# A change to a kernel

A Trainium2 kernel in raw Bass. Each change is traced through the code before it is run; then its result is given, and at the end why.

## The inputs

From the reference program:

~~~python
D_MODEL = 1024
BATCH = 1
SEQ = 256
DEPTH = 2
N_A = DEPTH // 2
PLE_DIM = 256
NORM_EPS = 1e-6
L2_EPS = 1e-6
GDN_QK_HEADS = 8
GDN_V_HEADS = 16
GDN_HEAD_DIM = 128
GDN_CONV = 4
GDN_CHUNK = 64
GDN_QK_W = GDN_QK_HEADS * GDN_HEAD_DIM
GDN_V_W = GDN_V_HEADS * GDN_HEAD_DIM
GDN_CONV_W = 2 * GDN_QK_W + GDN_V_W
GDN_IN_W = GDN_CONV_W + GDN_V_W + 2 * GDN_V_HEADS
NSA_HEADS = 16
NSA_GROUPS = 4
NSA_HEAD_DIM = 64
NSA_REP = NSA_HEADS // NSA_GROUPS
CMP_BLOCK = 32
CMP_STRIDE = 16
CMP_HIDDEN = 256
SEL_BLOCK = 64
SEL_TOPK = 16
WINDOW = 512
Q_BLOCK = 128
FORCED_SCORE = 1e4
NSA_Q_W = NSA_HEADS * NSA_HEAD_DIM
NSA_QG_W = NSA_Q_W + 3 * NSA_HEADS
NSA_KV_W = 6 * NSA_GROUPS * NSA_HEAD_DIM
FFN_HIDDEN = ((8 * D_MODEL + 3 * 256 - 1) // (3 * 256)) * 256
kernel_name = "yoco_gdn_nsa_hybrid"
_drawn_inputs = setup_inputs
def setup_inputs(seed: int = 0) -> dict:
    key = jax.random.key(seed)
    ks = jax.random.split(key, 24)
    f32 = jnp.float32
    n_b = DEPTH - N_A
    def nrm(k, shape, fan_in):
        return jax.random.normal(k, shape, f32) * (fan_in ** -0.5)
    def gain(k, shape):
        return 1.0 + 0.05 * jax.random.normal(k, shape, f32)
    dt = jnp.exp(jax.random.uniform(ks[10], (N_A, GDN_V_HEADS), f32, math.log(1e-3), math.log(1e-1)))
    return {
        "x": jax.random.normal(ks[0], (BATCH, SEQ, D_MODEL), f32),
        "p": jax.random.normal(ks[1], (DEPTH, BATCH, SEQ, PLE_DIM), f32),
        "mix_pre_norm": gain(ks[2], (DEPTH, D_MODEL)),
        "mix_post_norm": gain(ks[3], (DEPTH, D_MODEL)),
        "ffn_pre_norm": gain(ks[4], (DEPTH, D_MODEL)),
        "ffn_post_norm": gain(ks[5], (DEPTH, D_MODEL)),
        "gdn_w_in": nrm(ks[6], (N_A, D_MODEL, GDN_IN_W), D_MODEL),
        "gdn_conv_w": nrm(ks[7], (N_A, GDN_CONV, GDN_CONV_W), GDN_CONV),
        "gdn_a_log": jnp.log(jax.random.uniform(ks[8], (N_A, GDN_V_HEADS), f32, 1.0, 16.0)),
        "gdn_dt_bias": dt + jnp.log(-jnp.expm1(-dt)),
        "gdn_o_norm": gain(ks[9], (N_A, GDN_HEAD_DIM)),
        "gdn_w_out": nrm(ks[11], (N_A, GDN_V_W, D_MODEL), GDN_V_W),
        "kv_norm": gain(ks[12], (D_MODEL,)),
        "kv_w": nrm(ks[13], (D_MODEL, NSA_KV_W), D_MODEL),
        "cmp_pos": 0.1 * jax.random.normal(ks[14], (2, CMP_BLOCK, NSA_HEAD_DIM), f32),
        "cmp_w1": nrm(ks[15], (2, CMP_BLOCK * NSA_HEAD_DIM, CMP_HIDDEN), CMP_BLOCK * NSA_HEAD_DIM),
        "cmp_w2": nrm(ks[16], (2, CMP_HIDDEN, NSA_HEAD_DIM), CMP_HIDDEN),
        "nsa_w_qg": nrm(ks[17], (n_b, D_MODEL, NSA_QG_W), D_MODEL),
        "nsa_w_o": nrm(ks[18], (n_b, NSA_Q_W, D_MODEL), NSA_Q_W),
        "ffn_w_in": nrm(ks[19], (DEPTH, D_MODEL, 2 * FFN_HIDDEN), D_MODEL),
        "ffn_w_out": nrm(ks[20], (DEPTH, FFN_HIDDEN, D_MODEL), FFN_HIDDEN),
        "ple_w_in": nrm(ks[21], (DEPTH, PLE_DIM, D_MODEL), PLE_DIM),
        "ple_w_gate": nrm(ks[22], (DEPTH, D_MODEL, D_MODEL), D_MODEL),
    }
def setup_inputs(seed=0):
    import zlib
    import numpy as np
    out = dict(_drawn_inputs(seed))
    spreads = {}
    factors = {}
    for name, (base, spread) in spreads.items():
        noise = np.random.default_rng([zlib.crc32(name.encode()), seed]).standard_normal(out[name].shape)
        drawn = base * np.exp(spread * noise) if base else spread * noise
        out[name] = __import__('jax').numpy.asarray(drawn.astype(out[name].dtype))
    for name, factor in factors.items():
        out[name] = (out[name] * factor).astype(out[name].dtype)
    return out
~~~

## The kernel

This version passes the check below. Parts that the changes do not touch are left out, as marked.

~~~python
from contextlib import ExitStack
import concourse.bass as bass
from concourse import mybir
P = 128
T = 256
TT = T // P
DM = 1024
KD = DM // P
HK, HV, HD = 8, 16, 128
CONVW = (2 * HK + HV) * HD
FFN = 2816
KF = FFN // P
# ... lines 13 to 16 left out
UW = 256
# ... lines 18 to 29 left out
STAGES = [("qkv", 8), ("z", 4), ("gout", 4), ("fin0", 11), ("fout0", 6), ("pin0", 1), ("gate0", 2),
          ("kv", 3), ("q", 2), ("wo", 2), ("fin1", 11), ("fout1", 6), ("pin1", 1), ("gate1", 2)]
PAIRS = {s[0]: s[1] for s in STAGES}
U0 = {}
_u = 0
for _n, _p in STAGES:
    U0[_n] = _u
# ... lines 37 to 41 left out
RING_OFF = 160
FLIPPED = ("gate0", "kv", "q", "wo", "fin1", "fout1", "pin1")
def place(stage, q):
    if stage.startswith("pin"):
        return 1 if stage in FLIPPED else 0
    return 1 - q if stage in FLIPPED else q
# ... lines 48 to 53 left out
def build(nc, x, p, mix_pre_norm, mix_post_norm, ffn_pre_norm, ffn_post_norm, gdn_w_in, gdn_conv_w, gdn_a_log,
          gdn_dt_bias, gdn_o_norm, gdn_w_out, kv_norm, kv_w, cmp_pos, cmp_w1, cmp_w2, nsa_w_qg, nsa_w_o,
          ffn_w_in, ffn_w_out, ple_w_in, ple_w_gate, out):
    with ExitStack() as ctx:
# ... lines 58 to 61 left out
        raw = sb("w_raw", [P, 2, 8 * UW])
        whi = sb("w_hi", [P, 2, 8 * UW], F32R)
        wlo = sb("w_lo", [P, 2, 8 * UW], F32R)
# ... lines 65 to 191 left out
                if len(shape) > 1 else v
        def over(ap, axis, n):
            shape = list(ap.shape)
            shape.insert(axis, n)
            return ap.unsqueeze(axis).to_broadcast(shape)
        def gain(col, k):
            return vecs[:, col + k:col + k + 1]
        MIXPRE, MIXPOST, FFNPRE, FFNPOST, KVN, ONORM, POS = (0, 8), (16, 24), (32, 40), (48, 56), 64, 72, 96
        landed = [sem("landed0"), sem("landed1")]
        ring = landed + [sem(f"ring{i}") for i in range(2, RING)]
        S = {}
        for name in ("wt_act wt_dve hi_done lo_done hi_first lo_first unit_done x_in x_in1 w_first vec0_in vec_in small_in gain_in "
                     "cst_pool cst_dve mixg_ps mixg_sb xn_act xn_dve xt_ps h_ready "
                     "h_sq sq_ready root_done rpost_done xhi_done xlo_done vec_ps vec_sb pre_root rcol_done rb_ps rpre_done "
                     "res_ps res_sb ss_b fin_ps tr_ps ht_ps g_ps ple_m kv_ps v_sb kv_sb q_sb tk_ps tk_sb ba_ps ba_dve ba_act "
                     "tap_done conv_dve conv_extra conv_done silu_done l2_sq sum_ps sum_sb sumt_ps l2_dve l2_root cum_ps cum_act cum_dve "
                     "gtri_done kq_ps dA_ps dA_ex dQ_ps dQ_ex eq_ps eq_ex a_sb qk_sb qdec_sb kt_ps ktok_sb vt_ps bv_sb w_init "
                     "y_ps y_sb t_ps t_sb ap_sb wp_sb zq_hi zq_lo hi_half wq_hi mk_dve p0_act mx0_dve z_ps w_upd u_ps vn_sb fv_sb s_ps s_sb ks_ps r1_sb o_ps o_sb o_sq on_dve on_root on_rec ot_sb "
                     "ot_ps ohi_done olo_done zs_sb "
                     "sg_done hid_done fhi_done flo_done pt_ps phi_done plo_done sgm_done "
                     "ablk_act ablk_dve pts_act w1_in hid_ps hb_sb hid_sb kc_ps kc_sb "
                     "gt_ps gt_dve gt_done cs_ps cs_dve cs_act pct_ps pct_sb fx_dve "
                     "sc_ps mx_dve p_act rl_dve pw_dve ptr_ps av_ps ahi alo out_st").split():
            S[name] = sem(name)
        def block_copies(copy, v, done):
            for par in range(2):
                for e in range(2):
                    src = ckv[64 * e:64 * e + 64, v].rearrange("p t (n c r) -> p c t n r", c=8, r=2)[:, :, :, :, par]
                    dst = ablk[64 * par:64 * par + 64, v, :, 0:60].rearrange("p c (t e n) -> p c t e n", t=2, e=2)
                    for half in range(2):
                        for t in range(2):
                            last = copy(dst[:, 8 * half:8 * half + 8, t, e, :], src[:, :, t, half:half + NC], *cargs(v))
                        last.then_inc(done, 1)
# ... lines 225 to 230 stand in the diff
            return ap.rearrange("p h (m e b) -> p h m e b", e=2, b=b)[:, :, :, 0, :]
        def o_low(head):
            j, n = divmod(head, 4)
            return 2 * j + n if n < 2 else HK + 2 * j + n - 2
        def ring_raw(u):
            s = u % RING
            return raw[:, s, :] if s < 2 else gdn[:, 2048 * (s - 2):2048 * (s - 1)]
        def ring_count(u):
            return 32 * (u // RING) + (16 if u % RING == 0 else 32)
        block = ctx.enter_context(nc.Block())
        win = gdn_w_in[0].rearrange("(k p) n -> p k n", p=P)
        wout = gdn_w_out[0].rearrange("(k p) n -> p k n", p=P)
        fin = [ffn_w_in[i].rearrange("(k p) (s n) -> p k s n", p=P, s=2) for i in range(2)]
        fout = [ffn_w_out[i].rearrange("(k p) n -> p k n", p=P) for i in range(2)]
        pin = [ple_w_in[i].rearrange("(k p) n -> p k n", p=P) for i in range(2)]
        pgt = [ple_w_gate[i].rearrange("(k p) n -> p k n", p=P) for i in range(2)]
        wkv = kv_w.rearrange("(k p) n -> p k n", p=P)
        wvv = kv_w.rearrange("(k p) (s n) -> p k s n", p=P, s=3)
        wqg = nsa_w_qg[0].rearrange("(k p) n -> p k n", p=P)
        wwo = nsa_w_o[0].rearrange("(k p) n -> p k n", p=P)
        def source(stage, i, q):
            cols = bass.ds(i * (2 * UW) + q * UW, UW)
            if stage == "qkv":
                return win[:, :, cols]
            return wqg[:, :, cols]
        def wide_source(stage, u):
            if stage == "z":
                return win[:, 4 * (u % 2):4 * (u % 2) + 4, CONVW + (u // 2) * NW:CONVW + (u // 2 + 1) * NW]
            if stage == "gout":
                return wout[:, 4 * (u % 4):4 * (u % 4) + 4, (u // 4) * NW:(u // 4 + 1) * NW]
            if stage[:4] == "fout":
                k = sum(FOUT_K[:u % 6])
                return fout[int(stage[4])][:, k:k + FOUT_K[u % 6], (u // 6) * NW:(u // 6 + 1) * NW]
            w = wwo if stage == "wo" else pgt[int(stage[4])]
# ... lines 265 to 268 left out
        def _(sp):
            def halves(q, dst, src, n):
                for e in range(2):
                    part = slice(0, n // 2) if e == 0 else slice(n // 2, n)
                    sp.dma_start(dst[:, part, :], src[:, part, :]).then_inc(landed[q], 16)
            def pairs(q, src):
                dst = raw[:, q, :].rearrange("p (k s n) -> p k s n", s=2, n=UW)
                for e in range(2):
                    sp.dma_start(dst[:, :, e, :], src[:, :, e, :]).then_inc(landed[q], 16)
            def load(stage, i, q):
                halves(q, raw[:, q, :].rearrange("p (k n) -> p k n", n=UW), source(stage, i, q), KD)
            def load_wide(stage, u):
                n = unit_width(stage, u)
                if stage.startswith("pin"):
                    halves(u, raw[:, u, 0:n].rearrange("p (k n) -> p k n", n=NW),
                           pin[int(stage[3])][:, u, :].rearrange("p (c n) -> p c n", n=NW), 2)
                    return
                halves(u % 2, raw[:, u % 2, 0:n].rearrange("p (k n) -> p k n", n=NW), wide_source(stage, u), n // NW)
            def load_fin(layer, i, q):
                pairs(q, fin[layer][:, 4 * q:4 * q + 4, :, bass.ds(i * UW, UW)])
            def load_kv(u):
# ... lines 290 to 292 left out
                halves(u % 2, raw[:, u % 2, :].rearrange("p (k n) -> p k n", n=UW), kv_source(u), KD)
            sp.dma_start(h[:, 0, :], x[0, 0:P, :]).then_inc(S["x_in"], 16)
            sp.dma_start(h[:, 1, :], x[0, P:T, :]).then_inc(S["x_in1"], 16)
            first = raw[:, 0, :].rearrange("p (k n) -> p k n", n=UW)
            sp.dma_start(first[:, 0:4, :], source("qkv", 0, 0)[:, 0:4, :]).then_inc(S["w_first"], 16)
            sp.dma_start(first[:, 4:8, :], source("qkv", 0, 0)[:, 4:8, :]).then_inc(landed[0], 16)
            for u in range(1, 2 * PAIRS["qkv"]):
                if u >= RING:
                    sp.wait_ge(S["lo_done"], u - RING + 1)
                dst, src = ring_raw(u).rearrange("p (k n) -> p k n", n=UW), source("qkv", u // 2, u % 2)
                for part in (slice(0, 4), slice(4, 8)):
                    sp.dma_start(dst[:, part, :], src[:, part, :]).then_inc(ring[u % RING], 16)
            def stream(stage):
                for u in range(2 * PAIRS[stage]):
                    sp.wait_ge(S["lo_done"], U0[stage] + u - 1)
                    load_wide(stage, u)
            def ffn_weights(layer):
                with sp.Fori(0, PAIRS["fin0"]) as i:
                    for q in range(2):
                        sp.wait_ge(S["lo_done"], i * 2 + (U0[f"fin{layer}"] + q - 1))
# ... lines 313 to 318 left out
            for u in range(6):
                sp.wait_ge(S["lo_done"], U0["kv"] + u - 1)
                load_kv(u)
            for i in range(PAIRS["q"]):
                for q in range(2):
                    sp.wait_ge(S["lo_done"], U0["q"] + 2 * i + q - 1)
                    load("q", i, q)
            stream("wo")
# ... lines 327 to 334 left out
        def _(pool):
            g = nc.gpsimd
            def small_transfers():
                pool.wait_ge(landed[0], 16)
                pool.wait_ge(landed[1], 32)
# ... lines 340 to 349 left out
                for n, row in ((0, mix_post_norm[0]), (1, ffn_post_norm[0])):
                    pool.dma_start(pgain[:, n, :], row.partition_broadcast(P)).then_inc(S["gain_in"], 16)
            n = [0]
            def sel(dst, src, op, fill, base, pattern, cm):
                if n[0]:
                    pool.wait_ge(S["cst_pool"], n[0])
                g.affine_select(out=dst, in_=src, compare_op=op, fill=fill, base=base, pattern=pattern,
                                channel_multiplier=cm).then_inc(S["cst_pool"], 1)
                n[0] += 1
            pool.wait_ge(S["cst_dve"], 2)
            sel(ident[:, :], ident[:, :], ALU.not_equal, 1.0, 0, [[-1, P]], 1)
            pool.wait_ge(S["cst_dve"], N_DCST)
            sel(tri_le[:, :], ones[:, :], ALU.is_ge, 0.0, 0, [[1, P]], -1)
            sel(tri_gt[:, :], ones[:, :], ALU.is_gt, 0.0, 0, [[-1, P]], 1)
            sel(identb[:, :], ident[:, :], ALU.is_ge, 0.0, 0, [[0, P]], 0)
            sel(causb[:, :], causb[:, :], ALU.is_ge, NEG, 0, [[-1, P]], 1)
            sel(cmask[:, :, :], cmask[:, :, :], ALU.is_ge, NEG, -31, [[P, TT], [-16, NC]], 1)
            for v in range(1, LV):
                b = 1 << v
                m = masks[:, v, :].rearrange("p (m b) -> p m b", b=b)
                sel(m, m, ALU.is_ge, 0.0, 0, [[-b, P // b], [0, b]], 1)
                sel(m, m, ALU.is_ge, 0.0, b - 1, [[b, P // b], [0, b]], -1)
            for base in (0, -P):
                sel(even0[:, :], even0[:, :], ALU.not_equal, 1.0, base, [[-1, P]], 2)
            sel(rmask[:, :], rmask[:, :], ALU.is_ge, 0.0, 0, [[-NC, NR]], 1)
            sel(rmask[:, :], rmask[:, :], ALU.is_ge, 0.0, NC - 1, [[NC, NR]], -1)
            assert n[0] == N_CST
            small_transfers()
            w1 = cmp_w1.rearrange("v (c p) n -> p v c n", p=P)
            for part in range(8):
                pool.wait_ge(S["unit_done"], U0["fin0"] + 2 * part + 2)
                pool.dma_start(pw1[:, part // 4, 4 * (part % 4):4 * (part % 4) + 4, :],
                               w1[:, part // 4, 4 * (part % 4):4 * (part % 4) + 4, :]).then_inc(S["w1_in"], 16)
# ... lines 383 to 388 stand in the diff
            def transpose(o, i):
                return nc.tensor.transpose(o, i, ident[:, :])
            def unit_products(q, b, xh, xl, tile, k, start, stop):
                o, col = bank(b, 2, T)[:, tile, :], k * UW + tile * P
                mm(o, whi[:, q, col:col + P], xh(k), start=start, stop=False, skip_group_check=True)
                mm(o, whi[:, q, col:col + P], xl(k), start=False, stop=False, skip_group_check=True)
                return mm(o, wlo[:, q, col:col + P], xh(k), start=False, stop=stop, skip_group_check=True)
            def stage_unit(name, q, xh, xl, i, b):
                pe.wait_ge(S["lo_done"], i * 2 + (U0[name] + q + 1))
                for tile in range(2):
                    for k in range(KD):
                        last = unit_products(place(name, q), b, xh, xl, tile, k, k == 0, k == KD - 1)
                last.then_inc(S["unit_done"], 1)
            def token_products(q, n, b, xs, a, kk, k0, first, end):
                hi, lo = xs(k0 + kk, a)
                o, w_h, w_l = bank(b, NW), whi[:, q, kk * NW:(kk + 1) * NW], wlo[:, q, kk * NW:(kk + 1) * NW]
                mm(o, hi, w_h, start=first and kk == 0, stop=False, skip_group_check=True)
                mm(o, hi, w_l, start=False, stop=False, skip_group_check=True)
                return mm(o, lo, w_h, start=False, stop=end and kk == n - 1, skip_group_check=True)
            def unit_by_k(q, n, banks, xs, k0, first, end, ready=None):
                for kk in range(n):
                    if ready:
                        ready(k0 + kk)
                    for a in range(TT):
                        last = token_products(q, n, banks[a], xs, a, kk, k0, first, end)
                last.then_inc(S["unit_done"], 1)
            def unit_by_token(q, n, banks, xs, k0, first, end, first_done=None, ready=None, between=None):
                for a in range(TT):
                    for kk in range(n):
                        if ready:
                            ready(k0 + kk, a)
                        last = token_products(q, n, banks[a], xs, a, kk, k0, first, end)
                    if a == 0:
# ... lines 422 to 425 left out
                last.then_inc(S["unit_done"], 1)
# ... lines 427 to 434 left out
            def token(a):
                return slice(a * P, (a + 1) * P)
# ... lines 437 to 450 left out
            def post_stage(name, ks, banks, xs, ready=None, after_first=None):
                per = len(ks)
                for c in range(2):
                    for u in range(per):
                        pe.wait_ge(S["lo_done"], U0[name] + c * per + u + 1)
                        k0 = sum(ks[:u])
                        if u < per - 1:
                            unit_by_k(place(name, u % 2), ks[u], banks[c], xs, k0, u == 0, False, ready if c == 0 else None)
                        else:
                            unit_by_token(place(name, u % 2), ks[u], banks[c], xs, k0, u == 0, True, "res_ps",
# ... lines 461 to 463 left out
            def logit_rows(c0, n, b, hi_k, lo_k):
                o, cols = ps[0:n, b, 0:T], slice(c0, c0 + n)
# ... lines 466 to 500 left out
            for k in range(KD):
# ... lines 502 to 504 left out
                if k == 4:
                    pe.wait_ge(S["lo_done"], 1)
                for tile in range(2):
                    last = unit_products(0, QKV_BANKS[0], x_hi, x_lo, tile, k, k == 0 and tile == 0, k == KD - 1)
            last.then_inc(S["unit_done"], 1)
# ... lines 510 to 541 left out
            def delta(j):
# ... lines 543 to 569 left out
                def y_products(v, c):
# ... lines 571 to 577 left out
                    for n in range(2):
                        pair = slice(2 * n, 2 * n + 2)
# ... lines 580 to 603 left out
                def z_part(part):
                    q, kk = divmod(part, 4)
                    if kk < 3:
                        pe.wait_ge(S["zq_lo"], 3 * (2 * j + q) + kk + 1)
                    else:
                        pe.wait_ge(S["lo_done"], U0["z"] + 2 * j + q + 1)
# ... lines 610 to 613 left out
                    if kk == 3:
                        last.then_inc(S["unit_done"], 1)
# ... lines 616 to 697 left out
            def ffn_and_ple(layer):
# ... lines 699 to 710 left out
                def block_(i, par, before=None):
                    banks = (2 * par, 2 * par + 1)
                    pe.wait_ge(S["lo_done"], i * 2 + (U0[fin_] + 1))
                    unit_by_k(place(fin_, 0), 4, banks, x_tok, 0, True, False)
                    if before:
                        before()
                    pe.wait_ge(S["lo_done"], i * 2 + (U0[fin_] + 2))
                    unit_by_token(place(fin_, 1), 4, banks, x_tok, 4, False, True, "fin_ps")
# ... lines 719 to 723 left out
                pe.wait_ge(S["lo_done"], U0[fin_] + 1)
                unit_by_token(place(fin_, 0), 4, (0, 1), x_tok, 0, True, False, None, first_operand)
                pe.wait_ge(S["lo_done"], U0[fin_] + 2)
                unit_by_token(place(fin_, 1), 4, (0, 1), x_tok, 4, False, True, "fin_ps",
# ... lines 728 to 746 left out
                for u in range(2):
                    pe.wait_ge(S["lo_done"], U0[pin_] + u + 1)
                    for c in range(2):
                        for a in range(TT):
                            o, s, col = bank(4 + 2 * c + a, NW), place(pin_, u), u * DM + c * NW
                            mm(o, phl[:, u, token(a)], whi[:, s, col:col + NW], start=u == 0, stop=False, skip_group_check=True)
                            mm(o, phl[:, u, token(a)], wlo[:, s, col:col + NW], start=False, stop=False, skip_group_check=True)
                            last = mm(o, phl[:, 2 + u, token(a)], whi[:, s, col:col + NW], start=False, stop=u == 1,
                                      skip_group_check=True)
                    last.then_inc(S["unit_done"], 1)
                    turned_rows(u, hb + 4, gate_spot)
                g0 = x0 + 16
                for c in range(2):
                    for u in range(2):
                        pe.wait_ge(S["lo_done"], U0[gate_] + 2 * c + u + 1)
                        if u == 0:
                            pe.wait_ge(S["xlo_done"], g0 + (2, 4)[c])
                        unit_by_token(place(gate_, u), 4, ((2, 3), (0, 1))[c], x_tok, 4 * u, u == 0, u == 1, "g_ps" if u else None,
# ... lines 765 to 774 left out
            pe.wait_ge(S["lo_done"], U0["kv"] + 1)
            unit_by_token(place("kv", 0), 4, (2, 3), big_tok8, 0, True, False, None,
                          lambda k, a: pe.wait_ge(S["xlo_done"], 28 + k + 1), lambda: shared_turned(1))
            pe.wait_ge(S["lo_done"], U0["kv"] + 2)
            unit_by_token(place("kv", 1), 4, (2, 3), big_tok8, 4, False, True, "kv_ps",
# ... lines 780 to 825 left out
            halves = (slice(0, 64), slice(64, 128))
# ... lines 827 to 911 left out
            post_stage("wo", (4, 4), ((4, 5), (2, 3)), big_tok8, lambda k: pe.wait_ge(S["alo"], k + 1),
# ... lines 913 to 915 left out
        def _(act):
# ... lines 917 to 921 left out
            def split(stage, q, i=0):
                u = i * 2 + (U0[stage] + q)
# ... lines 924 to 926 left out
                else:
                    act.wait_ge(landed[q], i * 32 + (16 * U0[stage] + 16 + 16 * q - RING_OFF))
                if stage.startswith("pin"):
                    act.wait_ge(S["unit_done"], U0[stage] - 1)
                elif stage.startswith("gate") and q == 0 and isinstance(i, int) and i == 0:
                    act.wait_ge(S["unit_done"], U0[stage] - 2)
                elif not isinstance(u, int) or u >= 2:
                    act.wait_ge(S["unit_done"], u - 1)
                c0 = DM * q if stage.startswith("pin") else 0
                A(whi[:, place(stage, q), c0:c0 + n], ring_raw(u) if stage == "qkv" else raw[:, q, 0:n],
                  ACT.Copy).then_inc(S["hi_done"], 1)
            def split_halves(stage, q):
                act.wait_ge(landed[q], 16 * U0[stage] + 16 + 16 * q - RING_OFF)
                act.wait_ge(S["unit_done"], U0[stage] + q - 1)
                for part, done in ((slice(0, 2 * NW), "hi_half"), (slice(2 * NW, 4 * NW), "hi_done")):
                    A(whi[:, place(stage, q), part], raw[:, q, part], ACT.Copy).then_inc(S[done], 1)
# ... lines 943 to 958 left out
            def x_item(n, dst, src, scale=None):
                if n >= 2:
                    act.wait_ge(S["xlo_done"], n - 1)
                if scale is None:
                    A(dst, src, ACT.Copy).then_inc(S["xhi_done"], 1)
                else:
                    A(dst, src, ACT.Copy, scale=scale).then_inc(S["xhi_done"], 1)
# ... lines 966 to 970 left out
            def squares_of_y(n, name, banks, c, a):
                if a == 0:
                    act.wait_ge(S["res_ps"], 2 * n + c + 1)
                else:
                    act.wait_ge(S["unit_done"], U0[name] + PAIRS[name] * (c + 1))
# ... lines 976 to 1004 left out
            A(xn[:, 0, :], h[:, 0, :], ACT.Copy, scale=rcol[:, 0:1]).then_inc(S["xn_act"], 1)
            act.wait_ge(S["mixg_sb"], 1)
            for k in range(KD):
                act.wait_ge(S["xt_ps"], k + 1)
                A(xhi[:, k, :], bank((k + 1) % 8, T), ACT.Copy, scale=mixg[:, k:k + 1]).then_inc(S["xhi_done"], 1)
                if k == 1:
                    act.wait_ge(S["w_first"], 16)
                    A(whi[:, 0, 0:4 * UW], raw[:, 0, 0:4 * UW], ACT.Copy).then_inc(S["hi_first"], 1)
                if k == 3:
                    act.wait_ge(landed[0], 16)
                    A(whi[:, 0, 4 * UW:], raw[:, 0, 4 * UW:], ACT.Copy).then_inc(S["hi_done"], 1)
            split("qkv", 1)
            table(ACT.Silu)
            def taps(u):
                act.wait_ge(S["unit_done"], u + 1)
# ... lines 1020 to 1023 left out
                for n in range(2):
                    A(acc[:, u % 4, n, :], bank(QKV_BANKS[u % 4], 2, T)[:, n, :], ACT.Copy,
# ... lines 1026 to 1032 left out
            for u in range(14):
# ... lines 1034 to 1037 left out
                if u == 3:
                    act.wait_ge(S["small_in"], 16 * 9)
                    A(wtok[:, 0, :, 0:2 * HV], wba, ACT.Copy).then_inc(S["wt_act"], 1)
                    A(wtok[:, 0, :, 2 * HV:], wgt, ACT.Copy).then_inc(S["wt_act"], 1)
# ... lines 1042 to 1047 left out
            def quarter(u, part):
                q = u % 2
                if part == 0:
                    act.wait_ge(landed[q], 16 * (u - q) + 16 + 16 * q - RING_OFF)
                    act.wait_ge(S["unit_done"], u - 1)
                c4 = slice(part * 512, (part + 1) * 512)
                A(whi[:, q, c4], raw[:, q, c4], ACT.Copy).then_inc(S["hi_done" if part == 3 else "zq_hi"], 1)
            def z_quarter(m):
                if m < 32:
                    quarter(U0["z"] + m // 4, m % 4)
# ... lines 1058 to 1064 left out
            def delta(j):
                def turned(v, c):
                    act.wait_ge(S["t_ps"], 12 * j + 2 * (v - 1) + c + 1)
                    A(TTp[:, c], bank((5, 1)[c], 2, P), ACT.Copy).then_inc(S["t_sb"], 1)
                def w_packed(v, c):
                    act.wait_ge(S["w_upd"], 14 * j + 2 * (v - 1) + c + 1)
                    act.wait_ge(S["w_init"], 2 * j + c + 1)
                    A(Wp[:, c].rearrange("p n (h i) -> p (n h) i", i=64).rearrange("p h (m b) -> p h m b", b=1 << v),
                      even(W[:, c], 1 << v), ACT.Copy).then_inc(S["wp_sb"], 1)
                def a_packed(v):
# ... lines 1075 to 1078 left out
                    A(Ap[:, v % 2].rearrange("p h (m b) -> p h m b", b=1 << v),
                      even(dA.rearrange("p c h i -> p (c h) i"), 1 << v), ACT.Copy).then_inc(S["ap_sb"], 1)
                if j:
                    act.wait_ge(S["u_ps"], 2 * j)
                for c in range(2):
                    A(even(W[:, c], 1), even(over(ident[:, :], 1, 4), 1), ACT.Copy).then_inc(S["w_init"], 1)
# ... lines 1085 to 1091 left out
                A(ktok, bank(5, 2, 2, P), ACT.Copy).then_inc(S["ktok_sb"], 1)
# ... lines 1093 to 1109 left out
                A(Ss, bank(2, 4, P), ACT.Copy).then_inc(S["s_sb"], 1)
# ... lines 1111 to 1115 left out
                act.wait_ge(S["unit_done"], U0["z"] + 2 * j + 2)
# ... lines 1117 to 1128 left out
                else:
                    for part in range(4):
                        quarter(U0["gout"], part)
# ... lines 1132 to 1136 left out
            def o_out(c, j):
# ... lines 1138 to 1140 left out
                A(osb[:, c], bank((1, 3)[c], 4, P), ACT.Copy).then_inc(S["o_sb"], 1)
# ... lines 1142 to 1148 left out
            def o_split_hi_part(j, banks):
                for half in range(2):
                    act.wait_ge(S["ot_ps"], 2 * j + half + 1)
                    A(osplit[:, 2 * HK + 4 * j + 2 * half:2 * HK + 4 * j + 2 * half + 2, :], bank(banks[half], 2, T), ACT.Copy,
# ... lines 1153 to 1161 left out
            def ffn_and_ple(layer):
# ... lines 1163 to 1169 left out
                def silu_part(i, par, a):
                    if a == 0:
                        act.wait_ge(S["fin_ps"], i + (blocks + 1))
                    else:
                        act.wait_ge(S["unit_done"], i * 2 + (U0[fin_] + 2))
                    A(sil[:, par, a, :], bank(2 * par + a, 2, T)[:, 0, :], ACT.Silu,
                      scale=rcol[:, a:a + 1]).then_inc(S["sg_done"], 1)
                def hidden_hi(i, par):
                    act.wait_ge(S["tr_ps"], i + (blocks + 1))
                    A(big[:, bass.ds(i * 2, 2), :], bank(4 + par, 2, T), ACT.Copy).then_inc(S["fhi_done"], 1)
# ... lines 1180 to 1199 left out
                def extra(u):
                    if u == 2:
                        hidden_hi(10, 0)
                    if u == 3:
                        act.wait_ge(S["pt_ps"], layer + 1)
                        A(phl[:, 0:2, :], bank(6, 2, T), ACT.Copy).then_inc(S["phi_done"], 1)
# ... lines 1206 to 1214 left out
                def sigmoid(c, a):
                    if a == 0:
                        act.wait_ge(S["g_ps"], 2 * layer + c + 1)
                    else:
                        act.wait_ge(S["unit_done"], U0[gate_] + 2 * c + 2)
# ... lines 1220 to 1243 left out
            A(vtk[:, 0], bank(2, 2, T), ACT.Copy, scale=rcol[:, 0:1]).then_inc(S["v_sb"], 1)
            split("kv", 1, 1)
            A(vtk[:, 1], bank(3, 2, T), ACT.Copy, scale=rcol[:, 1:2]).then_inc(S["v_sb"], 1)
            act.wait_ge(S["rb_ps"], 1)
            A(rpre[:, :], bank(1, T), ACT.Copy).then_inc(S["rpre_done"], 1)
            A(rq, bank(1, T), ACT.Copy, scale=ND ** -0.5).then_inc(S["rpre_done"], 1)
# ... lines 1250 to 1262 left out
            split("q", 0, 1)
            split("q", 1, 1)
            act.wait_ge(S["gt_dve"], 2)
            A(gates[:, :, :], gates[:, :, :], ACT.Sigmoid).then_inc(S["gt_done"], 1)
            table(ACT.Exp)
            def cmp_exp(hf):
                act.wait_ge(S["cs_dve"], 9 * hf + 4)
                A(cs[:, hf], cs[:, hf], ACT.Exp).then_inc(S["cs_act"], 1)
            def cmp_copy(hf, b):
                act.wait_ge(S["pct_ps"], hf + 1)
                A(pct[0:60, 2 * hf:2 * hf + 2, :], ps[0:60, b, 0:512].rearrange("p (a b) -> p a b", a=2),
                  ACT.Copy).then_inc(S["pct_sb"], 1)
            def exps(p):
                for e in range(2):
                    i, s1, s0 = 2 * (p % 2) + e, bank(2 + 2 * e, 2, T), bank(3 + 2 * e, 2, P)
                    act.wait_ge(S["mx0_dve"], 2 * p + e + 1)
                    if p >= 2:
                        act.wait_ge(S["ptr_ps"], 4 * p + 2 * e - 6)
                    for b in range(2):
                        last = A(pr0[:, p % 2, e, b, :], s0[:, b, :], ACT.Exp, bias=hst[:, i, 1, b:b + 1],
                                 accum_out=hst[:, i, 2, b:b + 1])
                    last.then_inc(S["p0_act"], 1)
                    act.wait_ge(S["mx_dve"], 2 * p + e + 1)
                    for b in range(2):
                        last = A(pr1[:, p % 2, e, b, :], s1[:, b, :], ACT.Exp, bias=hst[:, i, 1, 2 + b:3 + b],
                                 accum_out=hst[:, i, 2, 2 + b:3 + b])
                    last.then_inc(S["p_act"], 1)
            def turned(p, e):
                if p >= 2:
                    act.wait_ge(S["av_ps"], p - 1)
                for b in range(2):
                    act.wait_ge(S["ptr_ps"], 4 * p + 2 * e + b + 1)
                    A(pts[:, p % 2, e, b], bank(6 + b, 3, P), ACT.Copy).then_inc(S["pts_act"], 1)
# ... lines 1296 to 1308 stand in the diff
            turned(0, 1)
            exps(1)
            cmp_copy(0, 0)
            for p in range(1, 8):
# ... lines 1313 to 1320 stand in the diff
                if p == 3:
                    cmp_copy(1, 7)
                if p < 7:
                    exps(p + 1)
                if p == 1:
                    cmp_exp(1)
            out_hi(7)
            post(2, "wo", ((4, 5), (2, 3)), "fin1")
            ffn_and_ple(1)
        @block.vector
        def _(dve):
            V = nc.vector
            stt = V.scalar_tensor_tensor
# ... lines 1334 to 1346 stand in the diff
                s = place(stage, q)
                last = V.tensor_tensor(wlo[:, s, cols], raw[:, q, cols], whi[:, s, cols], ALU.subtract)
                if part:
                    last.then_inc(S["lo_done"], 1)
            for t, v in ((rows, 0.0), (ident[:, :], 0.0), (epsc[:, 0:1], EPS), (epsc[:, 1:2], 1.0), (ones[:, :], 1.0),
                         (causb[:, :], 0.0), (cmask[:, :, :], 0.0), (kcz[:, :, :, :], 0.0), (rmask[:, :], 1.0),
                         (masks[:, :, :], 1.0), (even0[:, :], 0.0), (selt[:, :], 0.0)):
                V.memset(t, v).then_inc(S["cst_dve"], 1)
            dve.wait_ge(S["cst_dve"], N_DCST)
            V.memset(selt[:, 15:16], 1.0).then_inc(S["cst_dve"], 1)
            def rstd(n):
                dve.wait_ge(S["pre_root"], n)
                V.reciprocal(rcol[:, :], rcol[:, :]).then_inc(S["rcol_done"], 1)
            def x_item(n, dst, src, hi, scale=None):
                dve.wait_ge(S["xhi_done"], n + 1)
                if scale is None:
                    V.tensor_tensor(dst, src, hi, ALU.subtract).then_inc(S["xlo_done"], 1)
                else:
                    stt(out=dst, in0=src, scalar=scale, in1=hi, op0=ALU.mult, op1=ALU.subtract).then_inc(S["xlo_done"], 1)
            dve.wait_ge(S["mixg_ps"], 1)
            V.tensor_copy(mixg[:, :], bank(0, 16)).then_inc(S["mixg_sb"], 1)
            rstd(1)
            dve.wait_ge(S["rcol_done"], 1)
            dve.wait_ge(S["x_in1"], 16)
            V.tensor_scalar(xn[:, 1, :], h[:, 1, :], rcol[:, 1:2], None, ALU.mult).then_inc(S["xn_dve"], 1)
            dve.wait_ge(S["mixg_sb"], 1)
            for k in range(KD):
                x_item(k, xlo[:, k, :], bank((k + 1) % 8, T), xhi[:, k, :], mixg[:, k:k + 1])
                if k == 1:
                    dve.wait_ge(S["hi_first"], 1)
                    V.tensor_tensor(wlo[:, 0, 0:4 * UW], raw[:, 0, 0:4 * UW], whi[:, 0, 0:4 * UW],
                                    ALU.subtract).then_inc(S["lo_first"], 1)
                if k == 3:
                    dve.wait_ge(S["hi_done"], 1)
                    V.tensor_tensor(wlo[:, 0, 4 * UW:], raw[:, 0, 4 * UW:], whi[:, 0, 4 * UW:],
                                    ALU.subtract).then_inc(S["lo_done"], 1)
# ... lines 1383 to 1387 left out
            def conv(u):
                s, n0 = u % 4, 4 * u
                dve.wait_ge(S["tap_done"], 2 * u + 2)
                for m, j in enumerate((2, 1, 0)):
                    for n in range(2):
                        if m:
                            dve.wait_ge(S["conv_dve"], n0 + 2 * (m - 1) + n + 1)
                        late = acc[:, s, n, 3 - j:]
                        stt(out=late, in0=bank(QKV_BANKS[s], 2, T)[:, n, 0:T - 3 + j], scalar=cw[:, j, 2 * u + n:2 * u + n + 1],
                            in1=late, op0=ALU.mult, op1=ALU.add).then_inc(
# ... lines 1398 to 1454 left out
            for u in range(15):
# ... lines 1456 to 1460 left out
                if u == 4:
                    for n, (cols, w) in enumerate(((slice(0, 2 * HV), wba), (slice(2 * HV, 80), wgt))):
                        dve.wait_ge(S["wt_act"], n + 1)
                        V.tensor_tensor(wtok[:, 1, :, cols], w, wtok[:, 0, :, cols], ALU.subtract).then_inc(S["wt_dve"], 1)
# ... lines 1465 to 1477 left out
            def quarter(u, part):
                q = u % 2
                if part == 3:
                    dve.wait_ge(S["hi_done"], u + 1)
                else:
                    dve.wait_ge(S["zq_hi"], 3 * (u - U0["z"]) + part + 1)
                c4 = slice(part * 512, (part + 1) * 512)
                V.tensor_tensor(wlo[:, q, c4], raw[:, q, c4], whi[:, q, c4],
                                ALU.subtract).then_inc(S["lo_done" if part == 3 else "zq_lo"], 1)
            def z_quarter(m):
                if m < 32:
                    quarter(U0["z"] + m // 4, m % 4)
# ... lines 1490 to 1492 left out
            def delta(j):
# ... lines 1494 to 1508 left out
                def update(v, c):
# ... lines 1510 to 1515 left out
                    V.tensor_tensor(w, w if v else odd(over(ident[:, :], 1, 4), 1), z, ALU.subtract).then_inc(S["w_upd"], 1)
# ... lines 1517 to 1569 left out
                else:
                    for part in range(4):
                        quarter(U0["gout"], part)
# ... lines 1573 to 1590 left out
            def o_split_lo_part(j, banks):
                for half in range(2):
                    dve.wait_ge(S["ohi_done"], 2 * j + half + 1)
                    lo, hi = o_low(4 * j + 2 * half), 2 * HK + 4 * j + 2 * half
                    stt(out=osplit[:, lo:lo + 2, :], in0=bank(banks[half], 2, T), scalar=vecs[:, ONORM:ONORM + 1],
                        in1=osplit[:, hi:hi + 2, :], op0=ALU.mult, op1=ALU.subtract).then_inc(S["olo_done"], 1)
# ... lines 1597 to 1609 left out
            def post(n, name, banks, following, ready, extra=None, x_part=None):
# ... lines 1611 to 1627 left out
                for a in range(TT):
# ... lines 1629 to 1635 left out
                    for hh in range(2):
                        part = slice(hh * NW, (hh + 1) * NW)
# ... lines 1638 to 1641 left out
            def ffn_x_part(layer, a, ks):
                for k in ks:
                    tok = slice(a * P, (a + 1) * P)
                    x_item((8, 44)[layer] + (k // 4) * 8 + a * 4 + k % 4, xlo[:, k, tok],
                           bank(4 + 2 * a + k % 2, 4, P)[:, k // 2, :], xhi[:, k, tok], gain(FFNPRE[layer], k))
            def ffn_and_ple(layer):
# ... lines 1648 to 1655 left out
                def hidden_lo(i, par):
                    dve.wait_ge(S["fhi_done"], i + (blocks + 1))
                    V.tensor_tensor(big[:, bass.ds(i * 2 + KF, 2), :], bank(4 + par, 2, T), big[:, bass.ds(i * 2, 2), :],
                                    ALU.subtract).then_inc(S["flo_done"], 1)
# ... lines 1660 to 1679 left out
                def extra(u):
                    if u == 2:
                        hidden_lo(10, 0)
                    if u == 3:
                        dve.wait_ge(S["phi_done"], layer + 1)
                        V.tensor_tensor(phl[:, 2:4, :], bank(6, 2, T), phl[:, 0:2, :], ALU.subtract).then_inc(S["plo_done"], 1)
# ... lines 1686 to 1722 left out
            def times_row(dst, b, stage, u, row, done):
                dve.wait_ge(S["unit_done"], U0[stage] + u + 1)
# ... lines 1725 to 1732 left out
            for b in range(2):
                dve.wait_ge(S["unit_done"], U0["kv"] + 5 + b)
                for e in range(2):
                    src = slice(64 * e, 64 * e + 64)
# ... lines 1737 to 1768 left out
            def cmp_shifted(hf, b):
# ... lines 1770 to 1774 left out
                csw(V.tensor_tensor(csf, csf, over(m, 2, NC), ALU.subtract))
# ... lines 1776 to 1783 left out
                g4 = gates[:, :, :].rearrange("p a (h b) -> p a h b", b=3)
                csw(V.tensor_tensor(w.rearrange("p (a h) -> p a h", a=TT), l.rearrange("p (a h) -> p a h", a=TT),
                                    g4[:, :, 8 * hf:8 * hf + 8, 0], ALU.mult))
                csw(V.tensor_tensor(csf, csf, over(w, 2, NC), ALU.mult))
            n_rl = [0]
            def weights(p, e):
                i, par, head = 2 * (p % 2) + e, p % 2, 2 * p + e
                dve.wait_ge(S["p_act"], 2 * p + e + 1)
                l = hst[:, i, 2, :]
                l2 = l.rearrange("p (a b) -> p a b", a=TT)
                V.reciprocal(l, l).then_inc(S["rl_dve"], 1)
                dve.wait_ge(S["rl_dve"], n_rl[0] + 1)
                stt(out=l2, in0=l2, scalar=1e30, in1=gates[:, :, 3 * head + 1:3 * head + 3], op0=ALU.min,
                    op1=ALU.mult).then_inc(S["rl_dve"], 1)
                n_rl[0] += 2
                dve.wait_ge(S["rl_dve"], n_rl[0])
                for b in range(2):
                    V.tensor_scalar(pr0[:, par, e, b, :], pr0[:, par, e, b, :], l[:, b:b + 1], None, ALU.mult)
                    V.tensor_scalar(pr1[:, par, e, b, :], pr1[:, par, e, b, :], l[:, 2 + b:3 + b], None,
                                    ALU.mult).then_inc(S["pw_dve"], 1)
            def out_lo(p):
                dve.wait_ge(S["ahi"], p + 1)
                V.tensor_tensor(big[:, KD + p, :], bank(p % 2, T), big[:, p, :], ALU.subtract).then_inc(S["alo"], 1)
            split("q", 0, 1)
            q_out(0)
            dve.wait_ge(S["gt_ps"], 1)
            for a in range(TT):
                V.tensor_scalar(gates[:, a, :], bank(7, TT, 3 * NH)[:, a, :], rcol[:, a:a + 1], None,
                                ALU.mult).then_inc(S["gt_dve"], 1)
            split("q", 1, 1)
            q_out(1)
            dve.wait_ge(S["kc_ps"], 2)
            for e in range(2):
# ... lines 1817 to 1833 stand in the diff
                                ALU.mult).then_inc(S["fx_dve"], 1)
            for t in range(TT):
                for e in range(2):
                    maxima(0, e, t)
            cmp_shifted(0, 6)
            weights(0, 0)
            weights(0, 1)
            q_out(2)
            for t in range(TT):
                for e in range(2):
                    maxima(1, e, t)
            cmp_weighted(0)
            q_out(3)
            for p in range(1, 8):
                weights(p, 0)
                if p < 7:
                    maxima(p + 1, 0, 0)
                    maxima(p + 1, 1, 0)
                weights(p, 1)
                if p < 7:
                    maxima(p + 1, 0, 1)
                    maxima(p + 1, 1, 1)
                if p == 1:
                    cmp_shifted(1, 1)
# ... lines 1858 to 1868 stand in the diff
_INS = ["x", "p", "mix_pre_norm", "mix_post_norm", "ffn_pre_norm", "ffn_post_norm", "gdn_w_in", "gdn_conv_w",
        "gdn_a_log", "gdn_dt_bias", "gdn_o_norm", "gdn_w_out", "kv_norm", "kv_w", "cmp_pos", "cmp_w1", "cmp_w2",
        "nsa_w_qg", "nsa_w_o", "ffn_w_in", "ffn_w_out", "ple_w_in", "ple_w_gate"]
def kernel(**inputs):
    import numpy as np
    import concourse.bacc as bacc
    from concourse.bass_utils import run_bass_kernel_spmd
    nc = bacc.Bacc("TRN2", target_bir_lowering=False, num_devices=1)
    arrays, args = {}, []
    for name in _INS:
        a = np.ascontiguousarray(inputs[name])
        arrays[f"in_{name}"] = a
        args.append(nc.dram_tensor(f"in_{name}", a.shape, mybir.dt.from_np(a.dtype), kind="ExternalInput").ap())
    out = nc.dram_tensor("out_h", inputs["x"].shape, F32, kind="ExternalOutput").ap()
    build(nc, *args, out)
    r = run_bass_kernel_spmd(nc, [arrays], core_ids=[0])
    return r.results[0]["out_h"]
~~~

## The check

Each version is built for the chip and then run in the instruction-level simulator with its race detector on. The run must end, and the outputs must be finite and agree with the reference within bounds. A version can fail by a data race, a semaphore race, a deadlock, NaN or inf, wrong values, a read of memory that it has not written, or a refusal by the build. The simulator fills memory that was never written with NaN and refuses most reads of bytes that still belong to an earlier tile. The race detector takes semaphore waits and drains, with what follows from them, as order. Queue order serves between TensorE's matmuls and transposes, except in the row-tile case below; on another engine it does not order a compute instruction's write after an earlier compute instruction's read, whatever the distance. It also counts as data races, when nothing orders them, two engines on one PSUM bank and 32-partition quadrant, reads included; two matmuls from different row tiles of one tiling mode into one bank and quadrant; and two Pool instructions in which different Q7 cores both read or both write the same 16 partitions, the cores being counted from each operand's start partition. A wait on an engine's compute instruction covers its earlier compute instructions. Most reads of SBUF or PSUM bytes last written under another tensor's name are refused, padding included.

## Change 1, to the kernel above

~~~diff
--- before.py
+++ after.py
@@ -225,6 +225,9 @@
             copy(ablk[:, v, :, 60], vecs[:, POS + 16 * v:POS + 16 * v + 16], *cargs(v)).then_inc(done, 1)
         def cargs(v):
             return (ACT.Copy,) if v == 0 else ()
+        def splits_on_pool(stage, i):
+            late = ("wo", "fin1", "fout1", "pin1", "gate1")
+            return 2 if stage in late and not (stage == "wo" and i == 0) else 0
         def odd(ap, b):
             return ap.rearrange("p h (m e b) -> p h m e b", e=2, b=b)[:, :, :, 1, :]
         def even(ap, b):
@@ -383,6 +386,17 @@
             for n, row in ((0, mix_post_norm[1]), (1, ffn_post_norm[1])):
                 pool.wait_ge(S["res_sb"], 4 * n + 4)
                 pool.dma_start(pgain[:, n, :], row.partition_broadcast(P)).then_inc(S["gain_in"], 16)
+            for u in range(2):
+                s = place("wo", u)
+                pool.wait_ge(landed[u], 16 * U0["wo"] + 16 + 16 * u - RING_OFF)
+                pool.wait_ge(S["unit_done"], U0["wo"] + u - 1)
+                pool.wait_ge(S["lo_done"], U0["wo"] + u)
+                for part in range(4):
+                    c4 = slice(part * 512, (part + 1) * 512)
+                    g.tensor_copy(whi[:, s, c4], raw[:, u, c4]).then_inc(S["wq_hi"], 1)
+                    pool.wait_ge(S["wq_hi"], 4 * u + part + 1)
+                    last = g.tensor_tensor(wlo[:, s, c4], raw[:, u, c4], whi[:, s, c4], ALU.subtract)
+                last.then_inc(S["lo_done"], 1)
         @block.tensor
         def _(pe):
             mm = nc.tensor.matmul
@@ -1296,13 +1310,6 @@
             def out_hi(p):
                 act.wait_ge(S["av_ps"], p + 1)
                 A(big[:, p, :], bank(p % 2, T), ACT.Copy).then_inc(S["ahi"], 1)
-            def wo_quarter(m):
-                u, part = divmod(m, 4)
-                if part == 0:
-                    act.wait_ge(landed[u], 16 * U0["wo"] + 16 + 16 * u - RING_OFF)
-                    act.wait_ge(S["unit_done"], U0["wo"] + u - 1)
-                c4 = slice(part * 512, (part + 1) * 512)
-                A(whi[:, place("wo", u), c4], raw[:, u, c4], ACT.Copy).then_inc(S["hi_done" if part == 3 else "wq_hi"], 1)
             exps(0)
             cmp_exp(0)
             turned(0, 0)
@@ -1313,8 +1320,6 @@
                 if p > 1:
                     out_hi(p - 1)
                 turned(p, 0)
-                for m in ((0,), (1,), (2,), (3,), (4,), (5,), (6, 7))[p - 1]:
-                    wo_quarter(m)
                 turned(p, 1)
                 if p == 1:
                     out_hi(0)
@@ -1334,13 +1339,13 @@
             def split(stage, q, i=0):
                 u = i * 2 + (U0[stage] + q)
                 n = unit_width(stage, i * 2 + q) if isinstance(i, int) else 4 * NW
-                dve.wait_ge(S["hi_done"], u + 1)
+                dve.wait_ge(S["hi_done"], u + 1 - splits_on_pool(stage, i))
                 s, c0 = place(stage, q), DM * q if stage.startswith("pin") else 0
                 V.tensor_tensor(wlo[:, s, c0:c0 + n], ring_raw(u) if stage == "qkv" else raw[:, q, 0:n], whi[:, s, c0:c0 + n],
                                 ALU.subtract).then_inc(S["lo_done"], 1)
             def split_half(stage, q, part):
                 if part:
-                    dve.wait_ge(S["hi_done"], U0[stage] + q + 1)
+                    dve.wait_ge(S["hi_done"], U0[stage] + q + 1 - splits_on_pool(stage, 0))
                 else:
                     dve.wait_ge(S["hi_half"], (0 if stage == "fin0" else 2) + q + 1)
                 cols = slice(2 * NW * part, 2 * NW * (part + 1))
@@ -1817,17 +1822,6 @@
                 half = slice(64 * e, 64 * e + 64)
                 V.tensor_copy(kcz[half, :, e, :], ps[half, 6, 0:60].rearrange("p (g n) -> p g n", g=NG)).then_inc(S["kc_sb"], 1)
             V.tensor_copy(vrep[0:60], ps[0:60, 7, 0:256].rearrange("p (g d) -> p g d", g=NG)).then_inc(S["kc_sb"], 1)
-            def wo_quarter(m):
-                u, part = divmod(m, 4)
-                if part == 3:
-                    dve.wait_ge(S["hi_done"], U0["wo"] + u + 1)
-                else:
-                    dve.wait_ge(S["wq_hi"], 3 * u + part + 1)
-                c4 = slice(part * 512, (part + 1) * 512)
-                s = place("wo", u)
-                last = V.tensor_tensor(wlo[:, s, c4], raw[:, u, c4], whi[:, s, c4], ALU.subtract)
-                if part == 3:
-                    last.then_inc(S["lo_done"], 1)
             dve.wait_ge(S["kc_sb"], 3)
             for g in range(NG):
                 V.tensor_tensor(vz[0:60, g], over(vrep[0:60, g], 1, NR), over(rmask[0:60, :], 2, ND),
@@ -1858,11 +1852,8 @@
                 if p == 2:
                     cmp_weighted(1)
                 out_lo(p - 1)
-                if p >= 3:
-                    wo_quarter(p - 3)
-            for m in (5, 6, 7):
-                wo_quarter(m)
             out_lo(7)
+            dve.wait_ge(S["lo_done"], U0["wo"] + 2)
             post(2, "wo", ((4, 5), (2, 3)), "fin1", 12, None, lambda a, ks: ffn_x_part(1, a, ks))
             ffn_and_ple(1)
     return nc
~~~

### Trace

1. Hunks in order.
 - `splits_on_pool(stage, i)` is added: 2 for the stages from wo unit 2 onward, otherwise 0.
 - Pool block: for u in 0, 1 it waits on `landed[u]`, `unit_done` and `lo_done`. Then four quarters of 512 columns: a copy `raw` to `whi` (+1 `wq_hi`), a wait, and a subtract into `wlo`. The last subtract adds 1 to `lo_done`.
 - ACT: `wo_quarter` and its calls go. With them go 2 increments of `hi_done`, 6 of `wq_hi` and two pairs of waits.
 - DVE `split` and `split_half`: the `hi_done` target is lowered by `splits_on_pool`.
 - DVE: `wo_quarter` and its calls go, with waits on `hi_done` and `wq_hi` and two `lo_done` increments.
 - DVE: `dve.wait_ge(S["lo_done"], U0["wo"] + 2)` is added before `post(2, "wo", ...)`.

2. Unit numbers. Twice the pair counts give U0: qkv 0, z 16, gout 24, fin0 32, fout0 54, pin0 66, gate0 68, kv 72, q 78, wo 82, fin1 86, fout1 108, pin1 120, gate1 122. wo is in `FLIPPED`, so unit 82 goes from `raw` slot 0 to `whi`/`wlo` slot 1, and unit 83 from raw slot 1 to slot 0.

3. Does Pool's `landed` target match? u=0: 16·82+16−160 = 1168. u=1: 16·82+32−160 = 1184. Each unit from 16 on adds 32 to its semaphore. Units 16, 18 … 82 are 34 units, 1088; the remaining 80 must come from qkv on slot 0, which is 16+32+32 with three units there. On slot 1, 1184−1088 = 96 is three units of 32. The targets are those of the removed ACT code. The next load on slot 0, wo unit 84, waits for `lo_done` ≥ 82+2−1 = 83, which only Pool's first unit supplies, so no later increment can meet Pool's 1168 wait.

4. Is raw slot 0 overwritten while Pool reads it? The wait on 83 is met by the last subtract of unit 82. A wait on an engine's compute instruction covers its earlier compute instructions, so the four copies and the three unsignalled subtracts are covered. Slot 1: the load of unit 85 waits for 84, Pool's second increment. Both close.

5. Does Pool overwrite `whi` slot 1 under TensorE? Its previous content is q unit 80, by `place("q", 0)` = 1. Pool waits for `unit_done` ≥ 81, so units 0 to 80 are done. For u=1, slot 0 held unit 81, and the target 82 covers it. `wlo` has the same slots and readers. The last DVE writer is `split("q", 1, 1)`, giving `lo_done` 82, awaited by Pool's `pool.wait_ge(S["lo_done"], U0["wo"] + u)`. ACT's last `whi` write is ordered through that same DVE split, which waited on `hi_done`.

6. Two engines now increment `lo_done`. Can a wait be met by either? DVE brings it to 82. Pool waits for 82, adds to 83, waits for 83 and adds to 84. The next DVE increment is wo unit 84, inside `post`, after DVE's new wait for 84. The increments are totally ordered. No removed DVE increment remains between q and `post` in the printed code.

7. `hi_done` counts. Through q it stands at 82. ACT's next whole split is wo unit 84, making 83. DVE `split("wo", 0, 1)` waits 84+1−2 = 83; unit 85 waits 84. `split_half("fin1", 0, 1)` waits 86+1−2 = 85, the fin1 unit 0 increment. In the fin1 loop the helper compares the stage name first and returns 2, so a register `i` gives i·2+86+q+1−2. fout1 unit 0: 107. gate1 last, unit 125: 124, and 126 splits less 2 is 124. `quarter` serves only z and gout. `hi_half` never counted wo. Counts close; the calls inside `post` and the ffn bodies are partly left out.

8. Pool read after write. Copy part 0 then subtract: the Trainium skill, on the GPSIMD engine, says program order does not order the Q7 cores and a wait on the producer's semaphore is the remedy. The wait target is 4u+part+1: 1, 2, 3, 4 for unit 0 and 5 … 8 for unit 1. Only Pool increments `wq_hi` in the printed code. Every operand starts at partition 0 with 128 rows, so each core stays on its own 16 partitions. Parts write disjoint columns, and u=1 uses the other slots.

9. Operands on Pool: all are SBUF, no PSUM. `whi` and `wlo` are F32R and `raw` is fp32. Does the Pool copy round to F32R as ACT did? The elementwise path computes in fp32 and the output dtype is the same F32R tensor. The subtract then takes the stored `whi`, so hi+lo still equals the weight to within F32R rounding if the store rounds by dtype. The Trainium skill does not say how Pool stores float32r; this is a residual risk.

10. Can Pool deadlock? It first passes `res_sb` ≥ 8 (both layer 0 posts), then needs landed 82, `unit_done` 81 and 82 and `lo_done` 82. The loads of 82 and 83 wait for `lo_done` 81 and 82, supplied by DVE's q splits. TensorE finishes q from those. None needs a wo unit. DVE's wait for 84 then depends only on Pool. No cycle.

11. Did the old DVE increments guard PSUM? TensorE starts wo in banks 4 and 5 after `lo_done` 83. Previously this count came from DVE at p=6, after `maxima(7, 1, 1)`; now it may come much earlier. Pair scores live in banks 2 to 5, read by ACT `exps(7)` and by DVE `maxima(7)`. TensorE's own transposes of pair 7 consume `pr0` and `pr1` scaled by `weights(7, ...)`, signalled by `pw_dve`. `weights` waits for `p_act`, and `maxima(7)` stands earlier on DVE. A wait on pair 7's `pw_dve` therefore covers all score-bank readers; the TensorE attention lines are left out. In addition `ready` waits `alo` k+1; k=7 gives 8, after every DVE attention operation, before the second unit completes. Banks 2 and 3 start only after that.

12. Removed waits on ACT and DVE as accidental order. ACT's `out_hi(p)` waits `av_ps` and `turned` waits `ptr_ps`; `exps(p+1)` rewrites `hst[:, i, 2]` after `mx0_dve`, which on DVE follows the `weights(p-1)` reads. DVE `weights` waits `p_act` itself, `out_lo` waits `ahi`. After `out_lo(7)`, DVE has seen `ahi` 8, covering ACT's attention work. No printed access relied on the removed waits.

13. Handover back. ACT writes `whi` slot 1 for unit 84 after `unit_done` 83; TensorE did unit 82 only after `lo_done` 83, so Pool's reads and writes there are finished. DVE writes `wlo` slot 1 after `hi_done` 83 and its wait for 84. Unit 85 on slot 0 waits `unit_done` 84 the same way.

14. Weighing. No certain fault is found. The riskiest new access is Pool's early write of `whi`/`wlo` slots 1 and 0, closed by `pool.wait_ge(S["unit_done"], U0["wo"] + u - 1)` with the `lo_done` wait after it. The remaining doubts are F32R output on Pool and the left-out TensorE waits before banks 4 and 5. The forecast is a pass.

Verdict before the run: it passes the check (chance of passing: 80 in 100).

### Result

The version passed the check. It also gave the right result on a Trainium2 chip.

## Why change 1 passed

A near version failed with a semaphore race:

~~~text
SemaphoreRace: Activation (I-6853) increments semaphore 108:hi_done from 84 to 85 and is not ordered after Pool (I-495)'s wait for it >= 84, which can be met by Pool (I-493) (incremented it to 84) and also by this update: on hardware the wait may pass after either.
~~~

From that version to this one:

~~~diff
--- before.py
+++ after.py
@@ -226,4 +226,7 @@
         def cargs(v):
             return (ACT.Copy,) if v == 0 else ()
+        def splits_on_pool(stage, i):
+            late = ("wo", "fin1", "fout1", "pin1", "gate1")
+            return 2 if stage in late and not (stage == "wo" and i == 0) else 0
         def odd(ap, b):
             return ap.rearrange("p h (m e b) -> p h m e b", e=2, b=b)[:, :, :, 1, :]
@@ -391,10 +394,6 @@
                 for part in range(4):
                     c4 = slice(part * 512, (part + 1) * 512)
-                    if part < 3:
-                        g.tensor_copy(whi[:, s, c4], raw[:, u, c4]).then_inc(S["wq_hi"], 1)
-                        pool.wait_ge(S["wq_hi"], 3 * u + part + 1)
-                    else:
-                        g.tensor_copy(whi[:, s, c4], raw[:, u, c4]).then_inc(S["hi_done"], 1)
-                        pool.wait_ge(S["hi_done"], U0["wo"] + u + 1)
+                    g.tensor_copy(whi[:, s, c4], raw[:, u, c4]).then_inc(S["wq_hi"], 1)
+                    pool.wait_ge(S["wq_hi"], 4 * u + part + 1)
                     last = g.tensor_tensor(wlo[:, s, c4], raw[:, u, c4], whi[:, s, c4], ALU.subtract)
                 last.then_inc(S["lo_done"], 1)
@@ -1341,5 +1340,5 @@
                 u = i * 2 + (U0[stage] + q)
                 n = unit_width(stage, i * 2 + q) if isinstance(i, int) else 4 * NW
-                dve.wait_ge(S["hi_done"], u + 1)
+                dve.wait_ge(S["hi_done"], u + 1 - splits_on_pool(stage, i))
                 s, c0 = place(stage, q), DM * q if stage.startswith("pin") else 0
                 V.tensor_tensor(wlo[:, s, c0:c0 + n], ring_raw(u) if stage == "qkv" else raw[:, q, 0:n], whi[:, s, c0:c0 + n],
@@ -1347,5 +1346,5 @@
             def split_half(stage, q, part):
                 if part:
-                    dve.wait_ge(S["hi_done"], U0[stage] + q + 1)
+                    dve.wait_ge(S["hi_done"], U0[stage] + q + 1 - splits_on_pool(stage, 0))
                 else:
                     dve.wait_ge(S["hi_half"], (0 if stage == "fin0" else 2) + q + 1)
@@ -1855,4 +1854,5 @@
                 out_lo(p - 1)
             out_lo(7)
+            dve.wait_ge(S["lo_done"], U0["wo"] + 2)
             post(2, "wo", ((4, 5), (2, 3)), "fin1", 12, None, lambda a, ks: ffn_x_part(1, a, ks))
             ffn_and_ple(1)
~~~

The easiest place to break is the overlap of Pool's second wo unit, 83, with ACT's unit 84. ACT's `split` for unit 84 needs only `unit_done` 83 and the landed weights, whose load waits for `lo_done` 83. Pool's unit 82 supplies that count, so ACT may run while Pool is still in unit 83.

In the near version Pool counted its last quarter on `hi_done` and waited `U0["wo"] + u + 1` = 84. ACT's unit 84 added to the same semaphore. The message names exactly this: Pool's (I-493) increment or Activation's (I-6853) could meet the wait. A possible effect on a chip, not run, is a subtract reading `whi` before its copy lands.

Here all eight Pool copies count on `wq_hi`, which Pool alone increments, and `pool.wait_ge(S["wq_hi"], 4 * u + part + 1)` has one source. `hi_done` belongs to ACT alone, and `splits_on_pool` lowers DVE's later targets by 2. That lowering lets `hi_done` 83 say nothing of Pool's unit 83, so `dve.wait_ge(S["lo_done"], U0["wo"] + 2)` orders DVE's next `lo_done` increment after Pool's two. The rule for these `>=` waits and increments of 1 is that an increment a wait does not count must be ordered after that wait or after the increments it counts; in the near version ACT's was ordered after neither.

The trace in hindsight. The forecast was right. Steps 6 and 7 decided it: step 6 orders the `lo_done` increments through DVE's wait for 84, and step 7 recounts `hi_done` as 83, 84, 85, 107 and 124. Step 8 notes that Pool alone increments `wq_hi`, the property that `hi_done` lacked in the near version, though it does not name ACT's unit 84 as the rival.



Step 11 rested on left-out TensorE attention lines, and step 12 on the left-out `maxima` body. The result settles both for the simulator's race detector. It also eases step 9's doubt: with Pool's F32R copy and subtract the outputs agreed with the reference within bounds in the simulator and were right on the chip.

To carry over. When work moves to another engine that overlaps the old one's next unit, check at every `>=` wait on increments of 1 that each increment it does not count is ordered after the wait or after the increments it counts. If its increments leave a shared semaphore, recount the later targets and find what now orders the semaphores still shared.
